# A change to a kernel

A Trainium2 kernel in Tile for eight cores. Each change is traced through the code before it is run; then its result is given, and at the end why.

## The inputs

From the reference program:

~~~python
D_MODEL = 1024
BATCH = 1
SEQ = 512
DEPTH = 2
HEAD_DIM = 64
ROPE_THETA = 10000.0
GRID_W = 64
EPS = 1e-6
NEG_INF = -1e30
A_HEADS = 8
A_KV_HEADS = 2
A_BLOCK = 128
LRU_WIDTH = 512
LRU_BLOCKS = 8
LRU_BLOCK_W = LRU_WIDTH // LRU_BLOCKS
LRU_C = 8.0
CONV_W = 4
CONV_LEFT = 2
C_HEADS = 8
C_KV_HEADS = 2
C_HALF_WINDOW = 128
C_BLOCK = 128
D_PATTERNS = ((128, 1), (512, 4), (2048, 16))
D_GROUPS = 3
D_HEADS = 4
D_BLOCK = 64
N_BRANCH = 4
MLP_HIDDEN = 4 * D_MODEL
IN_SIZES = (
    A_HEADS * HEAD_DIM, A_KV_HEADS * HEAD_DIM, A_KV_HEADS * HEAD_DIM,
    LRU_WIDTH, LRU_WIDTH,
    C_HEADS * HEAD_DIM, C_KV_HEADS * HEAD_DIM, C_KV_HEADS * HEAD_DIM,
    D_GROUPS * D_HEADS * HEAD_DIM, D_GROUPS * D_HEADS * HEAD_DIM, D_GROUPS * D_HEADS * HEAD_DIM,
    N_BRANCH * D_MODEL,
)
N_IN = sum(IN_SIZES)
kernel_name = "hybrid_parallel_gated_encoder"
_drawn_inputs = setup_float32
def setup_float32(seed: int = 0) -> dict:
    key = jax.random.key(0)
    ks = jax.random.split(key, 20)
    f32 = jnp.float32
    def nrm(k, shape, scale):
        return jax.random.normal(k, shape, f32) * scale
    a0 = jax.random.uniform(ks[9], (DEPTH, 2, LRU_WIDTH), f32, 0.9, 0.999)
    p = a0 ** (1.0 / LRU_C)
    lru_lambda = jnp.log(p) - jnp.log1p(-p)
    return {
        "x": nrm(ks[0], (BATCH, SEQ, D_MODEL), 1.0),
        "norm_mix_g": 1.0 + nrm(ks[1], (DEPTH, D_MODEL), 0.02),
        "w_in": nrm(ks[2], (DEPTH, D_MODEL, N_IN), D_MODEL ** -0.5),
        "gate_bias": nrm(ks[3], (DEPTH, N_BRANCH, D_MODEL), 0.02),
        "qk_norm_g": 1.0 + nrm(ks[4], (DEPTH, 2, HEAD_DIM), 0.02),
        "conv_w": nrm(ks[5], (DEPTH, CONV_W, LRU_WIDTH), CONV_W ** -0.5),
        "conv_b": nrm(ks[6], (DEPTH, LRU_WIDTH), 0.02),
        "lru_gate_w": nrm(ks[7], (DEPTH, 2, 2, LRU_BLOCKS, LRU_BLOCK_W, LRU_BLOCK_W), LRU_BLOCK_W ** -0.5),
        "lru_gate_b": nrm(ks[8], (DEPTH, 2, 2, LRU_WIDTH), 0.02),
        "lru_lambda": lru_lambda,
        "sink_logit": nrm(ks[10], (DEPTH, C_HEADS), 1.0),
        "w_proj_a": nrm(ks[11], (DEPTH, A_HEADS * HEAD_DIM, D_MODEL), (A_HEADS * HEAD_DIM) ** -0.5),
        "w_proj_b": nrm(ks[12], (DEPTH, LRU_WIDTH, D_MODEL), LRU_WIDTH ** -0.5),
        "w_proj_c": nrm(ks[13], (DEPTH, C_HEADS * HEAD_DIM, D_MODEL), (C_HEADS * HEAD_DIM) ** -0.5),
        "w_proj_d": nrm(ks[14], (DEPTH, D_HEADS * HEAD_DIM, D_MODEL), (D_HEADS * HEAD_DIM) ** -0.5),
        "w_out": nrm(ks[15], (DEPTH, D_MODEL, D_MODEL), D_MODEL ** -0.5),
        "norm_mlp_g": 1.0 + nrm(ks[16], (DEPTH, D_MODEL), 0.02),
        "w_mlp1": nrm(ks[17], (DEPTH, D_MODEL, MLP_HIDDEN), D_MODEL ** -0.5),
        "w_mlp2": nrm(ks[18], (DEPTH, MLP_HIDDEN, D_MODEL), MLP_HIDDEN ** -0.5),
        "norm_final_g": 1.0 + nrm(ks[19], (D_MODEL,), 0.02),
    }
def setup_float32(seed=0):
    import zlib
    import numpy as np
    out = dict(_drawn_inputs(seed))
    spreads = {}
    factors = {'gate_bias': 8.0,
     'qk_norm_g': 8.0,
     'lru_gate_b': 8.0,
     'sink_logit': 8.0,
     'norm_final_g': 2.871}
    for name, (base, spread) in spreads.items():
        noise = np.random.default_rng([zlib.crc32(name.encode()), seed]).standard_normal(out[name].shape)
        drawn = base * np.exp(spread * noise) if base else spread * noise
        out[name] = __import__('jax').numpy.asarray(drawn.astype(out[name].dtype))
    for name, factor in factors.items():
        out[name] = (out[name] * factor).astype(out[name].dtype)
    return out
def setup_inputs():
    return {k: jnp.asarray(v).astype(jnp.bfloat16) for k, v in setup_float32(0).items()}
~~~

## The kernel

This version passes the check below. Parts that the changes do not touch are left out, as marked.

~~~python
import numpy as np
import ml_dtypes
import concourse.bass as bass
from concourse import mybir
BF = mybir.dt.bfloat16
F32 = mybir.dt.float32
ALU = mybir.AluOpType
AF = mybir.ActivationFunctionType
AX = mybir.AxisListType
GROUPS = [list(range(8))]
CORES = ("core_a", "core_b", "hbm")
NEG = -1e30
# ... lines 13 to 37 left out
def _tables():
    t = np.arange(512)
    rc, rs = _rope(t // 64, 32)
    cc, cs = _rope(t % 64, 32)
    sc, ss = _rope(t, 64)
# ... lines 43 to 56 left out
        pc, ps = s_c[:, tt], s_s[:, tt]
# ... lines 58 to 71 left out
    i2 = np.zeros((128, 128))
    i2[:64, 64:] = np.eye(64)
    i2[64:, 64:] = np.eye(64)
    pair = np.kron(np.ones((2, 2)), np.eye(64))
    blk = np.kron(eye2, np.ones((64, 64)))
    out["mats"] = np.stack([np.eye(128), pair / 1024, blk, i2, np.kron(eye2, rot("a")), np.kron(eye2, rot("s"))], 1)
    def neg(valid):
        return np.where(valid, 0.0, NEG)
    mc = []
    for n in range(4):
        base = 0 if n < 2 else 128
        q = 128 * n + i[:, None]
        k = base + np.arange(384)[None, :]
        mc.append(neg(np.abs(q - k) <= 128))
    out["mask_c"] = np.stack(mc, 1)
    m0 = []
    for p in range(2):
        rows = []
        for b in range(2):
            tq = 4 * i + 2 * b + p
            rows.append(neg(np.abs(tq[:, None] - t[None, :]) <= 64))
        m0.append(np.stack(rows, 1))
    out["mask_0"] = np.stack(m0, 0)
    dd = i[:, None] - i[None, :]
# ... lines 96 to 98 left out
def kernel(tc, ins, outs):
# ... lines 100 to 102 left out
    V, S, G, T = nc.vector, nc.scalar, nc.gpsimd, nc.tensor
    tabs = {}
    for k, v in _tables().items():
        dt = np.float32 if k == "tab_a" else ml_dtypes.bfloat16
        tabs[k] = nc.inline_tensor(np.ascontiguousarray(v.astype(dt)), name=k)
    cpool = tc.tile_pool(name="const", bufs=1)
    wpool = tc.tile_pool(name="weights", bufs=1)
    apool = tc.tile_pool(name="acts", bufs=1)
    pmm = tc.tile_pool(name="pmm", bufs=4, space=bass.MemoryType.PSUM)
    pbig = tc.tile_pool(name="pbig", bufs=2, space=bass.MemoryType.PSUM)
    with cpool as cp, wpool as wp, apool as ap, pmm as pm, pbig as pb:
        def ct(shape, dt, name):
            return cp.tile(list(shape), dt, name=name)
        def mm(shape=(128, 512), dt=F32, name="mm"):
            return pm.tile(list(shape), dt, name=name, tag="mm")
        def big():
            return pb.tile([128, 2, 512], F32, name="sbig", tag="sbig")
        def at(shape, dt, name, tag=None, bufs=None):
            return ap.tile(list(shape), dt, name=name, tag=tag or name, **({"bufs": bufs} if bufs else {}))
        def dep(later, first):
            tc.add_manual_dep(later.ins, first.ins.name, mybir.DependencyInfo(
                mybir.DependencyClass.Sync, mybir.DependencyReason.DATA), reason="pace loads")
        xres = ct([128, 512], F32, "xres")
        x16 = at([128, 512], BF, "x16", tag="mg")
# ... lines 127 to 129 left out
        S.dma_start(out=mats[:], in_=tabs["mats"][:, :, :])
        gmix = ct([128, 2, 512], BF, "gmix")
# ... lines 132 to 134 left out
        ident, _, blk, i2, _, r_s = (mats[:, j, :] for j in range(6))
        W = []
        w_in = ins["w_in"]
        for l in range(2):
            W.append({
                "in": wp.tile([128, 8, 1600], BF, name=f"win{l}"),
                "ab": wp.tile([128, 8, 128], BF, name=f"wab{l}"),
                "cd": wp.tile([128, 8, 128], BF, name=f"wcd{l}"),
            })
        hd, kv, dh, gd = pid * 64, (pid // 4) * 64, (pid // 2) * 64, pid * 128
        GATE = [(1088 + 128 * b, 128, 4864 + 1024 * b, gd) for b in range(4)]
        WIN = [
            (256, 64, 768, hd), (320, 64, 1280, hd),
            (0, 64, 0, hd), (64, 64, 512, kv), GATE[0],
            (128, 64, 1792, hd), (192, 64, 2304, kv),
            (384, 64, 640, kv), (448, 64, 2432, kv), (512, 64, 4096, dh),
            (576, 64, 2560, dh), (640, 64, 3328, dh), GATE[1],
            (704, 64, 2816, dh), (768, 64, 3072, dh),
            (832, 64, 3584, dh), (896, 64, 3840, dh),
            (960, 64, 4352, dh), (1024, 64, 4608, dh), GATE[2], GATE[3],
        ]
        pend = []
        def queue_in(l, a=0, b=None):
            wv = w_in[l].rearrange("(k p) c -> p k c", p=128)
            for dst, n, base, step in WIN[a:b]:
                pend.append((W[l]["in"][:, :, dst:dst + n], wv[:, :, bass.ds(step + base, n)]))
# ... lines 161 to 164 left out
        def queue_rest(l):
            wo = wp.tile([128, 8, 1024], BF, name="wo", tag="wo")
            w1 = wp.tile([128, 8, 512], BF, name="w1", tag="w1")
            w2 = wp.tile([128, 4, 1024], BF, name="w2", tag="w2")
            for t, nm, step in ((wo, "w_out", 2), (w1, "w_mlp1", 4), (w2, "w_mlp2", 2)):
                src = ins[nm][l].rearrange("(k p) c -> p k c", p=128)
                for k in range(0, t.shape[1], step):
                    pend.append((t[:, k:k + step, :], src[:, k:k + step, :]))
            W[l].update(wo=wo, w1=w1, w2=w2)
        def load(n, after=None):
            for j in range(min(n, len(pend))):
                dst, src = pend.pop(0)
                d = nc.sync.dma_start(out=dst, in_=src)
                if after is not None and j == 0:
                    dep(d, after)
# ... lines 180 to 185 left out
        vec = ct([128, NVEC], F32, "vec")
        def vload(key, off, n, src, lo=0, hi=128):
            r0 = VEC[key] + off
            pend.append((vraw[r0:r0 + n, lo:hi], src))
        def vecs(key, n):
            return vec[:, VEC[key]:VEC[key] + n]
        queue_in(0, 0, 4)
        load(3)
        vload("qkg", 0, 2, ins["qk_norm_g"].rearrange("l j d -> l (j d)"))
        vload("convw", 0, 8, ins["conv_w"].rearrange("l j c -> (l j) c"), 0, 64)
        vload("convb", 0, 2, ins["conv_b"][:, :], 0, 64)
        vload("convb", 0, 2, ins["conv_b"][:, :], 64, 128)
        for l in range(2):
            for d in range(2):
                vload("lgb", 2 * l, 2, ins["lru_gate_b"][l, d], 64 * d, 64 * d + 64)
        vload("lam", 0, 2, ins["lru_lambda"].rearrange("l d c -> l (d c)"))
        vload("gbias", 0, 8, ins["gate_bias"].rearrange("l b c -> (l b) c"))
        vload("gnorm", 0, 16, ins["norm_mlp_g"].rearrange("l (k c) -> (l k) c", c=128))
        gw = ct([64, 2, 2, 2, 64], BF, "gw")
        tab_a = ct([128, 2, 512], F32, "tab_a")
        for l in range(2):
            for d in range(2):
                pend.append((gw[:, l, :, d, :], ins["lru_gate_w"][l, d, :, 0].rearrange("g c e -> c g e")))
            if l == 0:
                queue_in(0, 4, 5)
                pend.append((tab_a[:], tabs["tab_a"][:, :, :]))
        tab_c = ct([128, 2, 512], BF, "tab_c")
        tk0 = ct([64, 2, 512], BF, "tk0")
        par = pid % 2
        td = ct([128, 4, 256], BF, "td")
        mskc = ct([128, 4, 384], BF, "mskc")
# ... lines 217 to 223 stand in the diff
        pend.append((tk0[:], tabs["tab_k0"][:, :, :]))
        pend.append((sinkr[:], ins["sink_logit"].rearrange("l o -> o l").broadcast_to([128, 2])))
        pend.append((td[:], tabs["tab_d"][bass.ds(par, 1)].rearrange("o p a t -> p (o a) t")))
        queue_in(0, 12, 13)
        pend.append((mskc[:], tabs["mask_c"][:, :, :]))
        queue_in(0, 13, 19)
        pend.append((msk0[:], tabs["mask_0"][bass.ds(par, 1)].rearrange("o p b t -> p (o b) t")))
        pend.append((msk12[:], tabs["mask_12"][:, :, :]))
# ... lines 232 to 240 stand in the diff
            t = ct([128, 1], F32, name)
            V.memset(t[:], val)
# ... lines 243 to 246 left out
        xpad = ct([64, 516], BF, "xpad")
# ... lines 248 to 250 left out
        sink = ct([128, 2], F32, "sink")
        lgbh = ct([128, 4], F32, "lgbh")
        gbh = ct([128, 8], F32, "gbh")
        sp4 = ct([128, 2], F32, "sp4")
        sp4n = ct([128, 2], F32, "sp4n")
        dg = ct([64, 2, 4, 128], BF, "dg")
        convw, convb, qkg = vecs("convw", 8), vecs("convb", 2), vecs("qkg", 2)
# ... lines 258 to 279 left out
        def exchange(dst_all, parts):
            with tc.collective(replica_groups=GROUPS, shared_outs=dst_all, sems=len(parts)) as cc:
                incs = []
                for j, (dst, src, kw) in enumerate(parts):
# ... lines 284 to 289 stand in the diff
        KO = [(c, i, 4 * (i // 2) + 2 * c + i % 2) for c in range(2) for i in range(4)]
        def sumsq(x, parts):
            ssq = at([128, 2], F32, "ssq")
            for c, sl in enumerate(parts):
# ... lines 294 to 308 left out
            return t[:, 2 * c:2 * c + 2, :].rearrange("p q (h t) -> p h q t", h=2)
        def mix_gather(l, x):
# ... lines 311 to 316 stand in the diff
            for q in range(4):
                T.matmul(pt[:, q, :], xg[:, 128 * q:128 * q + 128], dr[:], start=True, stop=True)
# ... lines 319 to 321 left out
            hl = at([128, 2, 4, 8, 64], BF, "hnlo", tag="b1")
            def v4(t):
                return t.rearrange("p (h q) t -> p h q t", h=2)
            mark = V.tensor_copy(v4(hi[0][:]), hq(pt, 0))
# ... lines 326 to 331 stand in the diff
                (hl[:].rearrange("p c k r t -> p (c k) r t"), lo[:].rearrange("p c k t -> p (c k) t"), lf)])
            f = [t[:].rearrange("p k r t -> p k (r t)") for t in hn]
            g = [hl[:, c].rearrange("p k r t -> p k (r t)") for c in range(2)]
            return f, g, mark
        def mlp_gather(l):
# ... lines 337 to 340 left out
            hn = [at([128, 4, 8, 64], BF, f"hn{c}") for c in range(2)]
            g = vecs("gnorm", 16).rearrange("p (l h q) -> p l h q", l=2, h=2)[:, l]
            for c in range(2):
# ... lines 344 to 350 stand in the diff
            return [t[:].rearrange("p k r t -> p k (r t)") for t in hn], r2
        ACT_ONLY = {mybir.EngineType.Activation}
        L, R = slice(0, 64), slice(64, 128)
        def layer(l, x):
            win, wab, wcd = W[l]["in"], W[l]["ab"], W[l]["cd"]
            hn, hl, mark = mix_gather(l, x)
            if l == 0:
                load(12, mark)
                derive()
                load(8)
                V.tensor_copy(xres[:], x16[:])
            def pace(n, ins_):
                load(n, ins_)
            def proj(c0, n, name, src=None):
                ps = mm((n, 512), F32, name)
                for c, i, k in KO:
                    T.matmul(ps[:], win[:, k, c0:c0 + n], hn[c][:, i, :], start=(c == 0 and i == 0), stop=(c == 1 and i == 3))
                return ps
            def proj_par(c0, n, name):
                ps = mm((n, 256), F32, name)
                for c, i, k in KO:
# ... lines 372 to 382 stand in the diff
            y2 = at([128, 512], BF, "y2")
            gy = y2
# ... lines 385 to 400 stand in the diff
                T.matmul(psg[:], gw[:, l, g].rearrange("p d e -> p (d e)"), xc[0:64, :], start=True, stop=True)
# ... lines 402 to 465 stand in the diff
                return t
            def recip_diag(ls, n, name):
                ri = at([128, n], F32, name + "r")
                V.reciprocal(ri[:], ls[:])
                d = at([128, n, 128], BF, name)
# ... lines 471 to 478 stand in the diff
            sc = []
            for n2 in range(2):
                base = 128 * n2
                sp = big()
                sc.append(sp)
                for u_ in range(2):
                    n = 2 * n2 + u_
                    T.matmul(sp[:, u_, 0:384], ident, mskc[:, n, :], start=True, stop=False)
                    T.matmul(sp[:, u_, 0:384], qc[:, 128 * n:128 * n + 128], kc[:, base:base + 384], start=False, stop=True)
# ... lines 488 to 566 stand in the diff
            for b in range(2):
# ... lines 568 to 573 stand in the diff
            for b in range(2):
                bs = slice(128 * b, 128 * b + 128)
                for g in range(2):
                    gs = slice(64 * g, 64 * g + 64)
                    T.matmul(s1[:, g, bs], q12[gs, bs], k12[gs, bs], start=False, stop=(b == 1))
# ... lines 579 to 589 stand in the diff
                for kb in range(4):
                    T.matmul(pt[:, kb, :], pa[:, n, 128 * kb:128 * kb + 128], da[:, n, :], start=True, stop=True)
                if n % 2:
# ... lines 593 to 609 stand in the diff
                for kb in range(4):
# ... lines 611 to 620 stand in the diff
                    T.matmul(pod[R, b, :], v12[:, b, 64 * g:64 * g + 64], pd1[:, b, g, :], start=(g == 0), stop=False)
                for kb in range(4):
# ... lines 623 to 638 stand in the diff
                ps = {b: mm(name="pj") for b in pairs}
                for r in range(8):
                    for b in pairs:
                        wt, yt = (wab, yab) if b < 2 else (wcd, ycd)
                        s = (L, R, L, R)[b]
                        if b < 3:
                            T.matmul(ps[b][:], wt[s, r, :], yt[s, r, :], start=(r == 0), stop=(r == 7))
                        elif r < 4:
                            mv = yt[s, 2 * r:2 * r + 2, 0:256].rearrange("p q (b i) -> p i b q", b=2)
# ... lines 648 to 661 stand in the diff
            pso = mm(name="pso")
            wo = W[l]["wo"]
            for r in range(8):
# ... lines 665 to 670 stand in the diff
            pm1 = [mm(name="m1") for _ in range(4)]
# ... lines 672 to 683 left out
            for c in range(2):
                ms, mrv = msb[:, c], mrb[:, c]
                for s2 in range(4):
# ... lines 687 to 693 left out
                    if s2 % 2:
                        mark = V.tensor_copy(ms[:, 2 * s2:2 * s2 + 2, :], ps[:])
                    else:
                        mark = S.activation(ms[:, 2 * s2:2 * s2 + 2, :], ps[:], AF.Copy)
                    pace(1, mark)
# ... lines 699 to 715 stand in the diff
            q = nc.sync if h == 0 else nc.scalar
            q.dma_start(out=out_dram[0].rearrange("(r t) d -> t r d", r=8)[:, :, 512 * h:512 * h + 512],
                        in_=allo[64 * h:64 * h + 64, :, :])
~~~

## The check

Each version is built for the chip and then run in the instruction-level simulator with its race detector on. The run must end, and the outputs must be finite and agree with the reference within bounds. A version can fail by a data race, a semaphore race, a deadlock, NaN or inf, wrong values, a read of memory that it has not written, or a refusal by the build. The simulator fills memory that was never written with NaN and refuses most reads of bytes that still belong to an earlier tile. Tile gives a tile its slot at its first write; tiles of one tag take their slots in the order in which the code first writes them, while other ready work may be reordered; a deadlock over slots is found when the kernel is built. The race detector takes semaphore waits and drains, with what follows from them, as order. Queue order serves between TensorE's matmuls and transposes, except in the row-tile case below; on another engine it does not order a compute instruction's write after an earlier compute instruction's read, whatever the distance. It also counts as data races, when nothing orders them, two engines on one PSUM bank and 32-partition quadrant, reads included; two matmuls from different row tiles of one tiling mode into one bank and quadrant; and two Pool instructions in which different Q7 cores both read or both write the same 16 partitions, the cores being counted from each operand's start partition. A wait on an engine's compute instruction covers its earlier compute instructions. Most reads of SBUF or PSUM bytes last written under another tensor's name are refused, padding included.

## Change 1, to the kernel above

~~~diff
--- before.py
+++ after.py
@@ -217,7 +217,6 @@
         msk0 = ct([128, 2, 512], BF, "msk0")
         msk12 = ct([128, 4, 128], BF, "msk12")
         sinkr = ct([128, 2], BF, "sinkr")
-        gfin16 = ct([128, 512], BF, "gfin16")
         queue_in(0, 5, 7)
         pend.append((tab_c[:], tabs["tab_c"][:, :, :]))
         queue_in(0, 7, 12)
@@ -232,9 +231,6 @@
         queue_in(0, 19, 21)
         queue_proj(0)
         queue_rest(0)
-        for h in range(2):
-            pend.append((gfin16[64 * h:64 * h + 64, :],
-                         ins["norm_final_g"][512 * h:512 * h + 512].unsqueeze(0).broadcast_to([64, 512])))
         queue_in(1)
         queue_proj(1)
         def col(val, name):
@@ -284,6 +280,10 @@
                     incs.append(cc.remote_dma_broadcast_einops(dst, src, remote_sem=cc.sems[j], **kw))
                 for j, (dst, src, kw) in enumerate(parts):
                     cc.wait_inc(cc.sems[j], incs[j], acquire=[dst])
+        def warm(n):
+            ps = mm(name="warm")
+            for _ in range(n):
+                T.matmul(ps[:], ident, gmix[:, 0, :], start=True, stop=True)
         REP = dict(repeat="R p f -> S p R f")
         REPK = dict(repeat="R p k t -> S p k R t")
         HALF = (slice(0, 256), slice(256, 512))
@@ -311,6 +311,7 @@
             xg = at([128, 512], F32, "xg", tag="qs")
             V.tensor_tensor(xg[:], x[:], gmix[:, l, :], op=ALU.mult)
             r = rstd_of(x)
+            warm(8)
             dr = at([128, 128], F32, "dr")
             V.tensor_scalar(dr[:], ident32[:], r[:], None, op0=ALU.mult)
             pt = mm((128, 4, 128), F32, "pt")
@@ -326,6 +327,7 @@
             S.activation(v4(hi[1][:]), hq(pt, 1), AF.Copy)
             for c in range(2):
                 V.tensor_tensor(v4(lo[:, c]), hq(pt, c), v4(hi[c][:]), op=ALU.subtract)
+            warm(12)
             lf = dict(repeat="R p c t -> S p c R t")
             exchange([hn[0][:], hn[1][:], hl[:]], [
                 (hn[0][:], hi[0][:], REPK), (hn[1][:], hi[1][:], REPK),
@@ -344,7 +346,9 @@
                 V.tensor_tensor(hi[c][:].rearrange("p (h q) t -> p h q t", h=2), hq(pt, c),
                                 g[:, :, 2 * c:2 * c + 2].unsqueeze(3).broadcast_to([128, 2, 2, 64]), op=ALU.mult)
             exchange([hn[0][:], hn[1][:]], [(hn[c][:], hi[c][:], REPK) for c in range(2)])
+            warm(4)
             ps = sumsq(xres, HALF)
+            warm(8)
             r2 = at([128, 1], F32, "rstd2")
             V.tensor_scalar(r2[:], ps[:], EPS, None, op0=ALU.add)
             V.reciprocal(r2[:], r2[:])
@@ -372,11 +376,16 @@
                     mv = hn[c][:, i, :].rearrange("p (i b q) -> p q b i", b=2, q=2)[:, bass.ds(ppar, 1)].rearrange("p q b i -> p (q b) i")
                     T.matmul(ps[:], win[:, k, c0:c0 + n], mv, start=(c == 0 and i == 0), stop=(c == 1 and i == 3))
                 return ps
-            gt = at([128, 4, 512], BF, "gt")
-            def gate(b):
-                ps = proj(1088 + 128 * b, 128, "gps")
-                return S.activation(gt[:, b, :], ps[:], AF.Tanh, scale=0.5, bias=gbh[:, 4 * l + b:4 * l + b + 1])
-            bxy = proj(256, 128, "bxy")
+            def accum(ps, c0, src, cs, first, last, n=128):
+                for c in cs:
+                    for i in range(4):
+                        k = 4 * (i // 2) + 2 * c + i % 2
+                        T.matmul(ps[:], win[:, k, c0:c0 + n], src[c][:, i, :], start=(first and c == 0 and i == 0), stop=(last and c == 1 and i == 3))
+            bxy, qkc = mm(name="bxy"), mm(name="qkc")
+            accum(bxy, 256, hn, (0,), True, False)
+            accum(qkc, 128, hn, (0,), True, False)
+            accum(bxy, 256, hn, (1,), False, True)
+            accum(qkc, 128, hn, (1,), False, True)
             S.activation(xpad[:, 2:514], bxy[0:64, :], AF.Copy)
             yv = at([128, 512], BF, "yv")
             S.activation(yv[R, :], bxy[R, :], AF.Copy)
@@ -385,16 +394,36 @@
             G.tensor_tensor(y2[R], yv[R], yv[R], op=ALU.mult)
             G.tensor_scalar(y2[R], y2[R], 0.044715, 1.0, op0=ALU.mult, op1=ALU.add)
             G.tensor_tensor(y2[R], y2[R], yv[R], op=ALU.mult)
+            def rope(ps, cs, sn, outs_):
+                n, f = ps.shape[0], ps.shape[1]
+                t = at([n, f], BF, "re", bufs=2)
+                S.activation(t[:], ps[:], AF.Copy)
+                a1 = at([n, f], BF, "rope1", bufs=2)
+                G.tensor_tensor(a1[:], t[:], cs, op=ALU.mult)
+                def turn():
+                    pr = mm((n, f), F32, "rot")
+                    T.matmul(pr[:], r_s[0:n, 0:n], t[:], start=True, stop=True)
+                    def fin():
+                        a2_ = at([n, f], BF, "rope2")
+                        V.tensor_tensor(a2_[:], pr[:], sn, op=ALU.mult)
+                        res = []
+                        for nm, sl in outs_:
+                            o = at([sl.stop - sl.start, f], BF, nm)
+                            V.tensor_tensor(o[:], a1[sl, :], a2_[sl, :], op=ALU.add)
+                            res.append(o)
+                        return res
+                    return fin
+                return turn
+            psc = mm(name="conv")
+            for t in range(4):
+                T.matmul(psc[:], dg[:, l, t, :], xpad[:, t:t + 512], start=(t == 0), stop=(t == 3))
+            turn = rope(qkc, tab_c[:, 0, :], tab_c[:, 1, :], [("qc", L), ("kc", R)])
+            xc = at([128, 512], BF, "xc")
+            S.activation(xc[:], psc[:], AF.Identity, bias=convb[:, l:l + 1])
+            fin = turn()
             psa = mm(name="qka")
-            for j, h in enumerate((hn, hl)):
-                if j == 1:
-                    psc = mm(name="conv")
-                    for t in range(4):
-                        T.matmul(psc[:], dg[:, l, t, :], xpad[:, t:t + 512], start=(t == 0), stop=(t == 3))
-                    xc = at([128, 512], BF, "xc")
-                    S.activation(xc[:], psc[:], AF.Identity, bias=convb[:, l:l + 1])
-                for c, i, k in KO:
-                    T.matmul(psa[:], win[:, k, 0:128], h[c][:, i, :], start=(j == 0 and c == 0 and i == 0), stop=(j == 1 and c == 1 and i == 3))
+            accum(psa, 0, hn, (0, 1), True, False)
+            qc, kc = fin()
             th = []
             for g in range(2):
                 psg = mm(name="lg")
@@ -402,64 +431,39 @@
                 tg = at([128, 512], F32, f"tg{g}")
                 S.activation(tg[:], psg[:], AF.Tanh, scale=0.5, bias=lgbh[:, 2 * l + g:2 * l + g + 1])
                 th.append(tg)
+            accum(psa, 0, hl, (0, 1), False, True)
+            sq = at([128, 512], BF, "sq")
+            S.activation(sq[:], psa[:], AF.Square)
+            qs = at([128, 512], F32, "qs")
+            S.activation(qs[:], psa[:], AF.Copy, scale=qkg[:, l:l + 1])
             a = at([128, 512], F32, "lru_a")
             S.activation(a[:], th[0][:], AF.Exp, scale=sp4n[:, l:l + 1], bias=sp4n[:, l:l + 1])
-            sq = at([128, 512], BF, "sq")
-            S.activation(sq[:], psa[:], AF.Square)
+            ty = at([128, 512], F32, "lru_t")
+            mark = S.activation(ty[:], th[0][:], AF.Tanh, scale=sp4[:, l:l + 1], bias=sp4[:, l:l + 1])
+            pace(4, mark)
+            S.activation(y2[R], y2[R], AF.Tanh, scale=0.7978845608028654)
+            g0 = mm(name="gps")
+            accum(g0, 1088, hn, (0, 1), True, True)
             pss = mm(name="pss")
             T.matmul(pss[:], blk, sq[:], start=True, stop=True)
-            qs = at([128, 512], F32, "qs")
-            S.activation(qs[:], psa[:], AF.Copy, scale=qkg[:, l:l + 1])
-            ty = at([128, 512], F32, "lru_t")
-            S.activation(ty[:], th[0][:], AF.Tanh, scale=sp4[:, l:l + 1], bias=sp4[:, l:l + 1])
-            mark = S.activation(y2[R], y2[R], AF.Tanh, scale=0.7978845608028654)
-            pace(4, mark)
             prt = mm(name="rota")
             T.matmul(prt[:], ra[:], qs[:], start=True, stop=True)
+            gt = at([128, 4, 512], BF, "gt")
+            def gate_act(b, ps):
+                return S.activation(gt[:, b, :], ps, AF.Tanh, scale=0.5, bias=gbh[:, 4 * l + b:4 * l + b + 1])
+            pace(3, gate_act(0, g0[:]))
             t1 = at([128, 512], F32, "t1")
             G.tensor_tensor(t1[:], qs[:], tab_a[:, 0, :], op=ALU.mult)
-            mark = gate(0)
-            pace(3, mark)
+            V.scalar_tensor_tensor(gy[R], y2[R], 1.0, yv[R], op0=ALU.add, op1=ALU.mult)
             V.tensor_tensor(qs[:], prt[:], tab_a[:, 1, :], op=ALU.mult)
             V.tensor_tensor(t1[:], t1[:], qs[:], op=ALU.add)
+            a2 = at([128, 512], F32, "lru_a2", tag="tg0")
+            G.tensor_tensor(a2[:], a[:], a[:], op=ALU.mult)
             rs = at([128, 512], F32, "rs")
             S.activation(rs[:], pss[:], AF.Ln, scale=1.0 / 64, bias=epsc[:])
             S.activation(rs[:], rs[:], AF.Exp, scale=-0.5)
-            V.tensor_tensor(t1[:], t1[:], rs[:], op=ALU.mult)
-            def rope(ps, cs, sn, outs_):
-                n, f = ps.shape[0], ps.shape[1]
-                t = at([n, f], BF, "re", bufs=2)
-                S.activation(t[:], ps[:], AF.Copy)
-                pr = mm((n, f), F32, "rot")
-                T.matmul(pr[:], r_s[0:n, 0:n], t[:], start=True, stop=True)
-                a1 = at([n, f], BF, "rope1")
-                a2_ = at([n, f], BF, "rope2")
-                G.tensor_tensor(a1[:], t[:], cs, op=ALU.mult)
-                V.tensor_tensor(a2_[:], pr[:], sn, op=ALU.mult)
-                res = []
-                for nm, sl, plo in outs_:
-                    w = sl.stop - sl.start
-                    o = at([plo + w, f], BF, nm)
-                    V.tensor_tensor(o[plo:plo + w, :], a1[sl, :], a2_[sl, :], op=ALU.add)
-                    res.append(o)
-                return res
-            qc, kc = rope(proj(128, 128, "qkc"), tab_c[:, 0, :], tab_c[:, 1, :], [("qc", L, 0), ("kc", R, 0)])
-            vs = at([128, 4, 3, 64], BF, "vs")
-            for n in range(4):
-                ps = mm((128, 192), F32, "vps")
-                for c, i, k in KO:
-                    T.matmul(ps[:], hn[c][:, i, 128 * n:128 * n + 128], win[:, k, 384:576], start=(c == 0 and i == 0), stop=(c == 1 and i == 3))
-                mark = S.activation(vs[:, n].rearrange("p b e -> p (b e)"), ps[:], AF.Copy)
-                pace(1, mark)
-            qa = at([128, 512], BF, "qa")
-            ka = at([128, 512], BF, "ka")
-            kl = at([64, 512], BF, "kl")
-            S.activation(ka[R], t1[R], AF.Copy)
-            mark = S.activation(qa[L], t1[L], AF.Copy)
-            pace(3, mark)
-            V.tensor_tensor(kl[:], t1[R], ka[R], op=ALU.subtract)
-            V.tensor_tensor(qa[R], t1[L], qa[L], op=ALU.subtract)
-            G.tensor_copy(ka[L], ka[R])
+            if l == 0:
+                V.tensor_copy(sink[:], sinkr[:])
             def negmax(mx, n, name):
                 t = at([128, n], F32, name)
                 V.tensor_scalar(t[:], mx[:], -1.0, None, op0=ALU.mult)
@@ -471,8 +475,6 @@
                 for j in range(n):
                     V.tensor_scalar(d[:, j, :], ident, ri[:, j:j + 1], None, op0=ALU.mult)
                 return d
-            if l == 0:
-                V.tensor_copy(sink[:], sinkr[:])
             mcx = at([128, 4], F32, "mcx")
             pc = at([128, 4, 384], BF, "pc")
             lc = at([128, 4], F32, "lc")
@@ -488,79 +490,106 @@
                 V.tensor_reduce(mcx[:, 2 * n2:2 * n2 + 2], sp[:, :, 0:384], axis=AX.X, op=ALU.max)
             V.tensor_scalar(mcx[:], mcx[:], sink[:, l:l + 1], None, op0=ALU.max)
             nmc = negmax(mcx, 4, "nmc")
-            (k0,) = rope(proj(640, 64, "k0ps"), tk0[:, 0, :], tk0[:, 1, :], [("k0", L, 0)])
+            V.tensor_tensor(t1[:], t1[:], rs[:], op=ALU.mult)
+            k0p = proj(640, 64, "k0ps")
+            vs = at([128, 4, 3, 64], BF, "vs")
+            def values(n2):
+                ps = mm((128, 2, 192), F32, "vps")
+                for u_ in range(2):
+                    n = 2 * n2 + u_
+                    for c, i, k in KO:
+                        T.matmul(ps[:, u_, :], hn[c][:, i, 128 * n:128 * n + 128], win[:, k, 384:576], start=(c == 0 and i == 0), stop=(c == 1 and i == 3))
+                return S.activation(vs[:, 2 * n2:2 * n2 + 2].rearrange("p n b e -> p n (b e)"), ps[:], AF.Copy)
             es = at([128, 4], F32, "es")
             S.activation(es[:], nmc[:], AF.Exp, bias=sink[:, l:l + 1])
-            for n in range(4):
-                mark = S.activation(pc[:, n, :], sc[n // 2][:, n % 2, 0:384], AF.Exp, bias=nmc[:, n:n + 1], accum_out=lc[:, n:n + 1])
-                if n % 2:
-                    pace(2, mark)
+            def exp_c(n):
+                return S.activation(pc[:, n, :], sc[n // 2][:, n % 2, 0:384], AF.Exp, bias=nmc[:, n:n + 1], accum_out=lc[:, n:n + 1])
+            exp_c(0)
+            mark = exp_c(1)
+            qa = at([128, 512], BF, "qa")
+            ka = at([128, 512], BF, "ka")
+            kl = at([64, 512], BF, "kl")
+            S.activation(ka[R], t1[R], AF.Copy)
+            S.activation(qa[L], t1[L], AF.Copy)
+            G.tensor_copy(ka[L], ka[R])
+            V.tensor_tensor(kl[:], t1[R], ka[R], op=ALU.subtract)
+            V.tensor_tensor(qa[R], t1[L], qa[L], op=ALU.subtract)
+            pace(2, mark)
+            exp_c(2)
+            exp_c(3)
+            turn = rope(k0p, tk0[:, 0, :], tk0[:, 1, :], [("k0", L)])
+            pace(3, values(0))
+            fin = turn()
+            pace(2, values(1))
+            (k0,) = fin()
+            V.scalar_tensor_tensor(a2[:], a2[:], 1.0, ty[:], op0=ALU.add, op1=ALU.mult)
             V.tensor_tensor(lc[:], lc[:], es[:], op=ALU.add)
+            dc = recip_diag(lc, 4, "dc")
             ma = at([128, 4], F32, "ma")
+            nma = at([128, 4], F32, "nma")
             pa = at([128, 4, 512], BF, "pa")
             la = at([128, 4], F32, "la")
             sa = []
             for n2 in range(2):
                 sp = big()
                 sa.append(sp)
+                h2_ = slice(2 * n2, 2 * n2 + 2)
                 for u_ in range(2):
                     ns = slice(256 * n2 + 128 * u_, 256 * n2 + 128 * u_ + 128)
                     T.matmul(sp[:, u_, :], qa[:, ns], ka[:], start=True, stop=False)
                     T.matmul(sp[:, u_, :], qa[L, ns], kl[:], start=False, stop=True)
-                V.tensor_reduce(ma[:, 2 * n2:2 * n2 + 2], sp[:], axis=AX.X, op=ALU.max)
-            nma = negmax(ma, 4, "nma")
-            a2 = at([128, 512], F32, "lru_a2", tag="tg0")
-            V.tensor_tensor(a2[:], a[:], a[:], op=ALU.mult)
-            V.scalar_tensor_tensor(a2[:], a2[:], 1.0, ty[:], op0=ALU.add, op1=ALU.mult)
-            V.scalar_tensor_tensor(gy[R], y2[R], 1.0, yv[R], op0=ALU.add, op1=ALU.mult)
+                V.tensor_reduce(ma[:, h2_], sp[:], axis=AX.X, op=ALU.max)
+                V.tensor_scalar(nma[:, h2_], ma[:, h2_], -1.0, None, op0=ALU.mult)
+            turn = rope(proj_par(576, 64, "q0ps"), td[L, 0, :], td[L, 1, :], [("q0", L)])
+            B_ = slice(0, 128)
+            q12p = proj_par(704, 128, "q12ps")
+            (q0,) = turn()()
             S.activation(a2[:], a2[:], AF.Ln, bias=tiny[:])
             sr = at([128, 512], BF, "sr", tag="lru_t")
             S.activation(sr[:], a2[:], AF.Exp, scale=0.5, bias=lnhalf[:])
-            (q0,) = rope(proj_par(576, 64, "q0ps"), td[L, 0, :], td[L, 1, :], [("q0", L, 0)])
-            B_ = slice(0, 128)
-            (q12,) = rope(proj_par(704, 128, "q12ps"), td[:, 0, :], td[:, 1, :], [("q12", B_, 0)])
-            (k12,) = rope(proj_par(832, 128, "k12ps"), td[:, 2, :], td[:, 3, :], [("k12", B_, 0)])
+            xs = at([128, 512], BF, "xs")
+            G.tensor_tensor(xs[:], xc[:], sr[:], op=ALU.mult)
+            turn = rope(q12p, td[:, 0, :], td[:, 1, :], [("q12", B_)])
+            k12p = proj_par(832, 128, "k12ps")
+            (q12,) = turn()()
+            def exp_a(n):
+                return S.activation(pa[:, n, :], sa[n // 2][:, n % 2, :], AF.Exp, bias=nma[:, n:n + 1], accum_out=la[:, n:n + 1])
+            exp_a(0)
+            mark = exp_a(1)
+            pace(3, mark)
+            turn = rope(k12p, td[:, 2, :], td[:, 3, :], [("k12", B_)])
+            vtp = proj_par(960, 128, "vtps")
+            (k12,) = turn()()
             vt = at([128, 256], BF, "vt")
-            S.activation(vt[:], proj_par(960, 128, "vtps")[:], AF.Copy)
+            S.activation(vt[:], vtp[:], AF.Copy)
+            exp_a(2)
+            pace(3, exp_a(3))
+            pct = at([128, 4, 3, 128], BF, "pct")
+            poc = mm((64, 512), F32, "poc")
+            def kbs_of(n):
+                return [kb for kb in (n - 1, n, n + 1) if 0 <= kb < 4]
+            def turn_c(n):
+                base = 0 if n < 2 else 1
+                m = len(kbs_of(n))
+                pt = mm((128, 3, 128), F32, "ptp")
+                for j, kb in enumerate(kbs_of(n)):
+                    o = 128 * (kb - base)
+                    T.matmul(pt[:, j, :], pc[:, n, o:o + 128], dc[:, n, :], start=True, stop=True)
+                if n % 2:
+                    V.tensor_copy(pct[:, n, 0:m], pt[:, 0:m])
+                else:
+                    S.activation(pct[:, n, 0:m], pt[:, 0:m], AF.Copy)
+            def val_c(n):
+                kbs = kbs_of(n)
+                for j, kb in enumerate(kbs):
+                    T.matmul(poc[:, 128 * n:128 * n + 128], vs[:, kb, 1, :], pct[:, n, j, :], start=(j == 0), stop=(j == len(kbs) - 1))
+            turn_c(0)
+            turn_c(1)
             v12 = at([128, 2, 128], BF, "v12")
             ps = mm((128, 2, 128), BF, "v12ps")
             for b in range(2):
                 T.transpose(ps[:, b, :], vt[:, 128 * b:128 * b + 128], ident)
             V.tensor_copy(v12[:], ps[:])
-            for n in range(4):
-                mark = S.activation(pa[:, n, :], sa[n // 2][:, n % 2, :], AF.Exp, bias=nma[:, n:n + 1], accum_out=la[:, n:n + 1])
-                if n % 2:
-                    pace(3, mark)
-            dc = recip_diag(lc, 4, "dc")
-            pct = at([128, 4, 3, 128], BF, "pct")
-            poc = mm((64, 512), F32, "poc")
-            for n in range(4):
-                kbs = [kb for kb in (n - 1, n, n + 1) if 0 <= kb < 4]
-                base = 0 if n < 2 else 1
-                pt = mm((128, 3, 128), F32, "ptp")
-                for j, kb in enumerate(kbs):
-                    o = 128 * (kb - base)
-                    T.matmul(pt[:, j, :], pc[:, n, o:o + 128], dc[:, n, :], start=True, stop=True)
-                m = len(kbs)
-                if n % 2:
-                    V.tensor_copy(pct[:, n, 0:m], pt[:, 0:m])
-                else:
-                    S.activation(pct[:, n, 0:m], pt[:, 0:m], AF.Copy)
-                for j, kb in enumerate(kbs):
-                    T.matmul(poc[:, 128 * n:128 * n + 128], vs[:, kb, 1, :], pct[:, n, j, :], start=(j == 0), stop=(j == m - 1))
-            yc = at([64, 512], BF, "yc")
-            V.tensor_copy(yc[:], poc[:])
-            u = th[1]
-            xs = at([128, 512], BF, "xs")
-            G.tensor_tensor(xs[:], xc[:], sr[:], op=ALU.mult)
-            V.scalar_tensor_tensor(u[:], th[1][:], 1.0, xs[:], op0=ALU.add, op1=ALU.mult)
-            h = at([128, 512], BF, "lru_h", tag="xs")
-            V.tensor_tensor_scan(h[0:64, :], a[0:64, :], u[0:64, :], 0.0, op0=ALU.mult, op1=ALU.add)
-            V.tensor_tensor_scan(h[64:128, ::-1], a[64:128, ::-1], u[64:128, ::-1], 0.0, op0=ALU.mult, op1=ALU.add)
-            psh = mm(name="hsum")
-            T.matmul(psh[R, :], i2[:, R], h[:], start=True, stop=True)
-            yb = at([128, 512], BF, "yb")
-            V.scalar_tensor_tensor(yb[R, :], psh[R, :], 0.5, gy[R, :], op0=ALU.mult, op1=ALU.mult)
             md = at([128, 2], F32, "md")
             md2 = at([128, 2], F32, "md2")
             s0 = big()
@@ -568,6 +597,10 @@
                 T.matmul(s0[:, b, :], ident, msk0[:, b, :], start=True, stop=False)
                 T.matmul(s0[:, b, :], q0[:, 128 * b:128 * b + 128], k0[:], start=False, stop=True)
             V.tensor_reduce(md[:], s0[:], axis=AX.X, op=ALU.max)
+            val_c(0)
+            turn_c(2)
+            val_c(1)
+            turn_c(3)
             s1 = big()
             for g in range(2):
                 T.matmul(s1[:, g, 0:256], ident, msk12[:, 2 * g:2 * g + 2, :], start=True, stop=False)
@@ -579,11 +612,19 @@
             V.tensor_reduce(md2[:], s1[:, :, 0:256].rearrange("p g (b i) -> p b g i", b=2), axis=AX.XY, op=ALU.max)
             V.tensor_tensor(md[:], md[:], md2[:], op=ALU.max)
             nmd = negmax(md, 2, "nmd")
+            da = recip_diag(la, 4, "da")
+            val_c(2)
+            val_c(3)
             ld = at([128, 2], F32, "ld")
             ld2 = at([128, 2], F32, "ld2")
             p0 = at([128, 2, 512], BF, "p0", tag="pc")
             p12 = at([128, 2, 2, 128], BF, "p12")
-            da = recip_diag(la, 4, "da")
+            for b in range(2):
+                S.activation(p0[:, b, :], s0[:, b, :], AF.Exp, bias=nmd[:, b:b + 1], accum_out=ld[:, b:b + 1])
+                mark = S.activation(p12[:, b], s1[:, :, 128 * b:128 * b + 128], AF.Exp, bias=nmd[:, b:b + 1], accum_out=ld2[:, b:b + 1])
+            pace(2, mark)
+            yc = at([64, 512], BF, "yc")
+            V.tensor_copy(yc[:], poc[:])
             pat = at([128, 4, 4, 128], BF, "pat")
             for n in range(4):
                 pt = mm((128, 4, 128), F32, "ptp")
@@ -593,17 +634,19 @@
                     V.tensor_copy(pat[:, n], pt[:])
                 else:
                     S.activation(pat[:, n], pt[:], AF.Copy)
+            u = th[1]
+            V.scalar_tensor_tensor(u[:], th[1][:], 1.0, xs[:], op0=ALU.add, op1=ALU.mult)
+            V.tensor_tensor(ld[:], ld[:], ld2[:], op=ALU.add)
+            dd = recip_diag(ld, 2, "dd")
+            h = at([128, 512], BF, "lru_h", tag="xs")
+            V.tensor_tensor_scan(h[0:64, :], a[0:64, :], u[0:64, :], 0.0, op0=ALU.mult, op1=ALU.add)
+            gA = big()
+            def gate_mm(b, ps):
+                for c, i, k in KO:
+                    T.matmul(ps, win[:, k, 1088 + 128 * b:1216 + 128 * b], hn[c][:, i, :], start=(c == 0 and i == 0), stop=(c == 1 and i == 3))
             poa = mm((64, 512), F32, "poa")
             for kb in range(4):
                 T.matmul(poa[:], vs[:, kb, 0, :], pat[:, :, kb, :], start=(kb == 0), stop=(kb == 3))
-            ya = at([64, 512], BF, "ya")
-            V.tensor_copy(ya[:], poa[:])
-            for b in range(2):
-                mark = S.activation(p0[:, b, :], s0[:, b, :], AF.Exp, bias=nmd[:, b:b + 1], accum_out=ld[:, b:b + 1])
-                S.activation(p12[:, b], s1[:, :, 128 * b:128 * b + 128], AF.Exp, bias=nmd[:, b:b + 1], accum_out=ld2[:, b:b + 1])
-                pace(3, mark)
-            V.tensor_tensor(ld[:], ld[:], ld2[:], op=ALU.add)
-            dd = recip_diag(ld, 2, "dd")
             pt0 = mm((128, 4, 2, 64), F32, "ptp")
             pt1 = mm((128, 2, 2, 128), F32, "ptp")
             for b in range(2):
@@ -611,10 +654,14 @@
                     T.matmul(pt0[:, kb, b, :], p0[:, b, 128 * kb:128 * kb + 128], dd[:, b, I0[kb]:I0[kb] + 64], start=True, stop=True)
                 for g in range(2):
                     T.matmul(pt1[:, b, g, :], p12[:, b, g, :], dd[:, b, :], start=True, stop=True)
+            ya = at([64, 512], BF, "ya")
+            S.activation(ya[:], poa[:], AF.Copy)
             pd0 = at([128, 4, 2, 64], BF, "pd0")
             S.activation(pd0[:], pt0[:], AF.Copy)
             pd1 = at([128, 2, 2, 128], BF, "pd1")
             V.tensor_copy(pd1[:], pt1[:])
+            V.tensor_tensor_scan(h[64:128, ::-1], a[64:128, ::-1], u[64:128, ::-1], 0.0, op0=ALU.mult, op1=ALU.add)
+            gate_mm(1, gA[:, 0, :])
             pod = mm((128, 2, 128), F32, "pod")
             for b in range(2):
                 for g in range(2):
@@ -623,16 +670,23 @@
                     T.matmul(pod[R, b, I0[kb]:I0[kb] + 64], vs[:, kb, 2, :], pd0[:, kb, b, :], start=False, stop=(kb == 3))
             yd = at([128, 256], BF, "yd", tag="vt")
             V.tensor_copy(yd[R, :], pod[R].rearrange("p b i -> p (b i)"))
-            for b in range(1, 4):
-                mark = gate(b)
-                pace(2, mark)
+            psh = mm(name="hsum")
+            T.matmul(psh[R, :], i2[:, R], h[:], start=True, stop=True)
+            yb = at([128, 512], BF, "yb")
+            V.scalar_tensor_tensor(yb[R, :], psh[R, :], 0.5, gy[R, :], op0=ALU.mult, op1=ALU.mult)
+            gate_mm(2, gA[:, 1, :])
+            gB = mm(name="gps")
+            gate_mm(3, gB[:])
+            pace(2, gate_act(1, gA[:, 0, :]))
+            pace(2, gate_act(2, gA[:, 1, :]))
+            pace(2, gate_act(3, gB[:]))
             yab = at([128, 8, 512], BF, "yab", tag="b1")
             ycd = at([128, 8, 512], BF, "ycd", tag="b2")
             exchange([yab[:], ycd[:]], [
+                (ycd[L], yc[:], REP),
+                (yab[L], ya[:], REP),
+                (ycd[R, :, 0:256], yd[R, :], REP),
                 (yab[R], yb[R, :], REP),
-                (yab[L], ya[:], REP),
-                (ycd[L], yc[:], REP),
-                (ycd[R, :, 0:256], yd[R, :], REP),
             ])
             mt = at([128, 4, 512], BF, "mt", tag="pa")
             def merge(pairs):
@@ -648,14 +702,15 @@
                             T.matmul(ps[b][:], wt[s, r, :], mv, start=(r == 0), stop=(r == 3))
                 for b in pairs:
                     V.scalar_tensor_tensor(mt[:, b, :], gt[:, b, :], 1.0, ps[b][:], op0=ALU.add, op1=ALU.mult)
-            merge((1, 0))
-            merge((2,))
-            merge((3,))
             m01 = at([128, 512], F32, "m01", tag="rs")
-            V.tensor_tensor(m01[:], mt[:, 0, :], mt[:, 1, :], op=ALU.add)
-            V.tensor_tensor(m01[:], m01[:], mt[:, 2, :], op=ALU.add)
+            merge((2, 3))
+            G.tensor_tensor(m01[:], mt[:, 2, :], mt[:, 3, :], op=ALU.add)
+            merge((0,))
+            V.tensor_tensor(m01[:], m01[:], mt[:, 0, :], op=ALU.add)
+            merge((1,))
+            warm(10)
             mg = at([128, 512], BF, "mg")
-            V.tensor_tensor(mg[:], m01[:], mt[:, 3, :], op=ALU.add)
+            V.tensor_tensor(mg[:], m01[:], mt[:, 1, :], op=ALU.add)
             mr = at([128, 8, 64], BF, "mr")
             a2a = dict(rearrange="R p S f -> S p R f")
             exchange([mr[:]], [(mr[:], mg[:].rearrange("p (s f) -> p s f", s=8), a2a)])
@@ -665,6 +720,13 @@
                 for hh in range(2):
                     T.matmul(pso[64 * hh:64 * hh + 64, :], mr[:, r, :], wo[:, r, 512 * hh:512 * hh + 512], start=(r == 0), stop=(r == 7))
             V.scalar_tensor_tensor(xres[:], pso[:], 0.5, xres[:], op0=ALU.mult, op1=ALU.add)
+            if l == 1:
+                load(100)
+                gfin16 = at([128, 512], BF, "gfin16", tag="kl")
+                W[1]["gfin"] = gfin16
+                for h in range(2):
+                    nc.sync.dma_start(out=gfin16[64 * h:64 * h + 64, :],
+                                      in_=ins["norm_final_g"][512 * h:512 * h + 512].unsqueeze(0).broadcast_to([64, 512]))
             h2, r2 = mlp_gather(l)
             w1, w2 = W[l]["w1"], W[l]["w2"]
             hid = at([128, 4, 512], BF, "hid", tag="pat")
@@ -699,17 +761,20 @@
                 parts.append((mrv, ms, a2a))
             exchange([p[0] for p in parts], parts)
             for c in range(2):
+                warm(8 if c == 0 else 4)
                 psx = mm((128, 256), F32, "psx")
                 for r in range(8):
                     T.matmul(psx[:], ident, parts[c][0][:, r, :], start=(r == 0), stop=(r == 7))
                 V.scalar_tensor_tensor(xres[:, HALF[c]], psx[:], r2[:], xres[:, HALF[c]], op0=ALU.mult, op1=ALU.add)
-        layer(0, x16)
-        load(100)
-        queue_rest(1)
-        layer(1, xres)
+        E = mybir.EngineType
+        with tc.manual_schedule(engines={E.SP, E.Activation, E.PE, E.DVE}):
+            layer(0, x16)
+            load(100)
+            queue_rest(1)
+            layer(1, xres)
         r = rstd_of(xres)
         fin = at([128, 512], BF, "fin", tag="mg")
-        V.scalar_tensor_tensor(fin[:], xres[:], r[:], gfin16[:], op0=ALU.mult, op1=ALU.mult)
+        V.scalar_tensor_tensor(fin[:], xres[:], r[:], W[1]["gfin"][:], op0=ALU.mult, op1=ALU.mult)
         allo = at([128, 8, 512], BF, "allo", tag="b1")
         exchange([allo[:]], [(allo[:], fin[:], REP)])
         for h in range(2):
~~~

### Trace

1. The diff, hunk by hunk.
- gfin16 and its two queue entries leave the const pool and `pend`.
- `warm(n)` is added: matmuls of `ident` by `gmix[:, 0, :]` into an "mm" PSUM tile that nothing reads. It is called in mix_gather, mlp_gather, after merge and before psx.
- `gt`/`gate` go. `accum` interleaves bxy and qkc, both full 128x512 mm tiles.
- `rope` is split into copy, `turn` and `fin`, moved up, and first used on qkc with `tab_c`. The convolution, psa and the gates are reordered around it.
- The sink copy and the branch C scores (`mskc`, sc) now come before values, k0 and their paces. values uses two tiles instead of four.
- Branches A, C and D and the scan are reordered. Gates 1 to 3 use big tile gA and mm tile gB.
- The exchange parts and merges are reordered, and m01 is partly on Pool.
- gfin16 becomes an acts tile with tag "kl", loaded in layer 1.
- Both layers run under `manual_schedule` for SP, Activation, PE and DVE.

2. `warm`. Do its operands exist? `gmix` is read two lines above the first call (`V.tensor_tensor(xg[:], x[:], gmix[:, l, :]`), and `ident` is in `mats`, loaded at the top. Shapes are 128x128 by 128x512, and the output is 128x512 in fp32, which is one bank. Every matmul has start=True, so nothing accumulates. All are on TensorE with one tile shape, and the Trainium skill's PSUM page has PSUM writes land in issue order. With no reader, the slot is freed by the last matmul. Harmless.

3. `accum` for bxy and qkc. Each accumulates in its own mm tile, hence its own bank. c=0, i=0 gives start and c=1, i=3 gives stop. Two open groups in different banks do not clear each other's bits. Columns 256..383 are WIN[0..1] and columns 128..255 are WIN[5..6]. Whether those loads precede depends on the queue, counted next.

4. The load queue for layer 0. `queue_in(0, 0, 4)` adds WIN[0..3] and `load(3)` takes three, leaving WIN[3] as entry 1. The vloads are qkg 1, convw 1, convb 2, lgb 4, lam 1, gbias 1, gnorm 1: eleven, so entries 2 to 12. Then gw for l=0 is 13 and 14, WIN[4] is 15, tab_a 16, gw for l=1 is 17 and 18, WIN[5] and WIN[6] are 19 and 20, tab_c is 21, WIN[7..11] are 22 to 26, tk0 27, sinkr 28, td 29, WIN[12] 30, mskc 31, WIN[13..18] 32 to 37, msk0 38, msk12 39. The removed gfin16 entries stood after these, so the numbers do not move.

5. The consumption. `load(12, mark)` takes 1 to 12, exactly the last vector rows that `derive()` needs, which confirms the numbering. `load(8)` takes 13 to 20. So qkc has its weights (19, 20), psa has WIN[2..3], psg has gw, and g0 has WIN[4]. The bodies of `derive` and the norm helpers are left out; no printed line pops anything more.

6. Who writes `tab_c` before rope reads it? In the old text the marks `pace(4, mark)` and `pace(3, mark)` came before `rope(proj(128, 128, "qkc"), tab_c...)`, so entries 21 to 27 were issued and tab_c was written. In the new text `turn = rope(qkc, tab_c[:, 0, :], ...)` runs `G.tensor_tensor(a1[:], t[:], cs, op=ALU.mult)` at once, and `fin()` reads `tab_c[:, 1, :]` on DVE. Both stand before the first `pace(4, mark)` of the layer, after the lru_t Tanh. At that point entry 20 is the last issued. Entry 21, the DMA into `tab_c`, is traced later. A dependency from a DMA not yet traced cannot hold the read back; the later DMA is instead a writer behind an earlier reader. tab_c sits in the bufs=1 const pool with no memset printed, so the read finds unwritten bytes.

7. Is that a single slip by one entry, which an unseen load might cover? Going on: `pace(4, mark)` issues 21 to 24 and `pace(3, gate_act(0, ...))` issues 25 to 27. Then `V.tensor_copy(sink[:], sinkr[:])` needs entry 28, and the sc matmuls `T.matmul(sp[:, u_, 0:384], ident, mskc[:, n, :], ...)` need entry 31. The next pace is `pace(2, mark)` after exp_c(1), which gives 28 and 29. So sinkr and mskc are read ahead of their loads too. Formerly four `pace(1)` and one `pace(3)` in the values block stood between, reaching 34. A hidden pop would have to supply eleven entries to cover all three. The k0 rope does close: tk0 is 27, issued before it.

8. Layer 1 does not have this fault, since these constants were all popped in layer 0 or by `load(100)`.

9. Could program order plus slots deadlock? mm has four slots: bxy, qkc, conv and rot fill them; psa takes bxy's, which Activation releases by two copies earlier in its order. psg0 and psg1 take those of qkc and conv, both released by earlier Activation work. On the big tag, sa needs sc released by exp_c(0..3), s0 and s1 need sa released by exp_a, and gA needs s0 released by the p0 Exps; each release stands earlier in program order than the write. poc stays held from val_c(0) to the yc copy, leaving three slots, enough for ptp, v12ps and the ptp tiles after them. No cycle appears.

10. gfin16 with tag "kl": the slot has the size of the larger tile, [128, 512] bf16. Layer 1's kl is last read by the sa matmuls, traced before, so the release covers it. `load(100)` empties the queue first. Both halves are written before `fin` reads them.

11. Pool's additions: `G.tensor_tensor` on a, mt, xc and sr all use SBUF operands, so no PSUM operand reaches Pool. merge((2, 3)) and its m01 add are likewise SBUF only. The gates in gA use separate banks for halves 0 and 1.

12. Weighing. Slots, banks and operands close. The load queue does not: tab_c, then sinkr and mskc, are read in layer 0 before the DMA that fills them is issued in program order. This holds on every schedule, because the missing edge is in the trace itself. The first expected symptom is a refused read of never-written memory at the qkc rope, ahead of any NaN seen downstream. The remaining doubt is an unseen pop in the left-out helpers.

Verdict before the run: it reads memory that it has not written, or goes out of bounds (chance of passing: 13 in 100).

### Result

The version read memory that it had not written, or went out of bounds.

~~~text
concourse.bass_interp.WorkerFailure: Worker process crashed during simulation: 1 (exit code 1), 2 (exit code 1), 3 (exit code 1), 4 (exit code 1), 5 (exit code 1), 6 (exit code 1), 7 (exit code 1), 8 (exit code 1)
Worker 1 raised RuntimeError: Attempt to read data for sbuf tensor tab_c_143 (id: 22) accessed memory that's uninitialized
(The other workers' errors are in this exception's `raised`, and on stderr.)
~~~

## Trying a fix

Steps 6 and 7 found it: `tab_c_143` is `tab_c`, entry 21, while only 20 are issued; `sinkr` (28) and `mskc` (31) follow. The same slip leaves `k12p` one short: it needs 35 of 34. Pacing before the merges falls from 56 to 48, likely short for `wo`.

~~~diff
--- before.py
+++ after.py
@@ -362,5 +362,5 @@
                 load(12, mark)
                 derive()
-                load(8)
+                load(9)
                 V.tensor_copy(xres[:], x16[:])
             def pace(n, ins_):
@@ -452,5 +452,5 @@
             def gate_act(b, ps):
                 return S.activation(gt[:, b, :], ps, AF.Tanh, scale=0.5, bias=gbh[:, 4 * l + b:4 * l + b + 1])
-            pace(3, gate_act(0, g0[:]))
+            pace(6, gate_act(0, g0[:]))
             t1 = at([128, 512], F32, "t1")
             G.tensor_tensor(t1[:], qs[:], tab_a[:, 0, :], op=ALU.mult)
@@ -623,5 +623,5 @@
                 S.activation(p0[:, b, :], s0[:, b, :], AF.Exp, bias=nmd[:, b:b + 1], accum_out=ld[:, b:b + 1])
                 mark = S.activation(p12[:, b], s1[:, :, 128 * b:128 * b + 128], AF.Exp, bias=nmd[:, b:b + 1], accum_out=ld2[:, b:b + 1])
-            pace(2, mark)
+            pace(6, mark)
             yc = at([64, 512], BF, "yc")
             V.tensor_copy(yc[:], poc[:])
~~~

The counts become 21 before `rope`, 31 before `sinkr` and `mskc`, 38 before `k12p`, and 56 before the merges, as in the passing kernel. No tile is added, and each load waits only for an Activation mark earlier in program order, so no cycle is expected. The remaining risk is a second fault behind the first: the manual schedule with its slots, a Pool race, or the reused `kl` slot. Chance of passing: 76 in 100.

The patched version passed the check.

The run bears out the cause. The patch cures the fault: the entries are issued before their reads, and all that is given up is the later issue of some loads that the change had brought. The chip was not tried. No run tested the hunks alone; the last rests partly on the left-out `queue_proj`. "each load waits only for an Activation mark" is false: `dep` binds only a call's first DMA, `load(9)` has no mark, and `load(12, mark)` waits on a DVE copy.

## Why change 1 failed

The deciding rule, that for most reads the bytes read must be written by an instruction traced before the read, comes from the code and the message. Dependencies come from accesses in program order, so a load popped later would only wait behind the read. Before the change, `pace(4, mark)` and `pace(3, mark)` stood ahead of the first rope, and the values block's paces ahead of the `sinkr` and `mskc` reads. A chip would be harmed (not run): the multiply would use whatever bytes lay in SBUF.

The trace in hindsight. The forecast was right, and step 6 decided it; the queue count of steps 4 and 5 recounts.

Step 7 is false in "would have to supply eleven entries to cover all three": four suffice, since 20 + 4 covers `tab_c` and the two paces add seven, reaching `mskc` at 31.

Its further faults, `sinkr` and `mskc`, are real by the code (not run alone), and the patched version issues both in time. A fourth was missed in the trace: `proj_par(832, 128, "k12ps")` needs WIN[16], entry 35, with 34 issued; that too is repaired.

Step 11 is false in "merge((2, 3)) and its m01 add are likewise SBUF only": merge reads its `ps` tiles from PSUM, on DVE; only the m01 add runs on Pool, with SBUF operands, so no PSUM operand reaches Pool.

The doubt about left-out pops is settled for `tab_c`. Reaching simulation settles step 9's build deadlock doubt.

To carry over. When a change moves reads ahead of calls that pop a shared load queue, or lets those calls pop fewer entries, recount which entry has been issued at each affected read of a constant or weight slice.
